# A change to a kernel

A Trainium2 kernel in raw Bass. Each change is traced through the code before it is run; then its result is given, and at the end why.

## The inputs

From the reference program:

~~~python
D_MODEL = 1024
BATCH = 1
SEQ = 512
DEPTH = 2
CHUNK = 64
N_MIXERS = 2
N_MLSTM = (DEPTH + 1) // 2
N_DIFF = DEPTH // 2
M_HEADS = 4
M_DK = D_MODEL // M_HEADS
M_DV = D_MODEL // M_HEADS
M_CONV = 4
M_IN_COLS = 2 * M_HEADS * M_DK + 2 * M_HEADS * M_DV + 2 * M_HEADS
D_HEADS = 8
D_HD = D_MODEL // (2 * D_HEADS)
D_VD = 2 * D_HD
D_IN_COLS = 3 * D_HEADS * D_VD
Q_BLOCK = 128
REL_BUCKETS = 32
REL_MAX_DIST = 128
D_FF = 2816
FFN_CONV = 3
LN_EPS = 1e-5
DEEPNORM_ALPHA = (2.0 * DEPTH) ** 0.25
DEEPNORM_BETA = (8.0 * DEPTH) ** -0.25
CTX_LEN = 256
GRID_W = 64
HEAD_DIM = 64
N_HEADS = D_MODEL // HEAD_DIM
CONV_CH = D_MODEL // 2
FOURIER_CH = D_MODEL // 2
FOURIER_GROUP = 64
CONV_WIDTH = 3
WIN_ROWS = 8
WIN_COLS = 16
D_FF_2 = 4 * D_MODEL
N_MOD = 6
EPS = 1e-6
_drawn_inputs = setup_inputs
def setup_inputs(seed=0):
    out = dict(first_inputs(seed))
    for name, value in second_inputs(seed + 1).items():
        if name != "x":
            out[name + "_2"] = value
    return out
def setup_inputs(seed=0):
    import zlib
    import numpy as np
    out = dict(_drawn_inputs(seed))
    spreads = {}
    factors = {'m_conv_b': 8.0,
     'm_norm_g': 8.0,
     'd_norm_g': 8.0,
     'f_conv_b': 5.436,
     'ctx_2': 24.464,
     'norm_mix_g_2': 5.683,
     'norm_mlp_g_2': 37.688,
     'na_q_g_2': 200.0,
     'na_k_g_2': 200.0,
     'na_rpb_2': 200.0,
     'c_ctx_2': 8.0,
     'na_w_qkv_2': 8.0,
     'na_w_out_2': 8.0}
    for name, (base, spread) in spreads.items():
        noise = np.random.default_rng([zlib.crc32(name.encode()), seed]).standard_normal(out[name].shape)
        drawn = base * np.exp(spread * noise) if base else spread * noise
        out[name] = __import__('jax').numpy.asarray(drawn.astype(out[name].dtype))
    for name, factor in factors.items():
        out[name] = (out[name] * factor).astype(out[name].dtype)
    return out
~~~

## The kernel

This version passes the check below. Parts that the changes do not touch are left out, as marked.

~~~python
from contextlib import ExitStack
import numpy as np
import concourse.bass as bass
from concourse import mybir
F32 = mybir.dt.float32
F32R = mybir.dt.float32r
ALU = mybir.AluOpType
ACT = mybir.ActivationFunctionType
AX = mybir.AxisListType.X
ds = bass.ds
P = 128
D = 1024
KT = D // P
T = 512
C = 256
TC = T + C
HALF_TC = TC // 2
FF = 2816
FT = FF // P
MLP_GROUPS = 4
ALPHA = 4.0 ** 0.25
LAMBDA_INIT = 0.8 - 0.6 * float(np.exp(-0.3))
MH, DK = 4, 256
DH, DHD = 8, 64
NH, NHD = 16, 64
GRID = 64
ROWS = T // GRID
WIN = 16
MASKED = -1e30
NA_KEY0 = (0, 64, 192, 256)
NA_MASK = (0, 1, 1, 2)
NA_VTILES = (0, 64, 128, 192, 256, 320, 384)
LN_SHIFT = (1, 1, 4, 1)
LN_TILES = (((), (0, 1), (2,), (3,), (4,), (5,), (6,), (7,)),) * 2 + \
# ... lines 35 to 41 stand in the diff
        nonlocal j0
        groups = ADA_GROUPS.get(ada, (0, n // 4))
        phases.append(dict(kind=kind, n=n, layer=layer, src=src, fill=fill, nk=nk, ctx=ctx, ada=ada, groups=groups,
                           j0=j0, seen=kinds.get(kind, 0), **more))
        j0 += n
        kinds[kind] = kinds.get(kind, 0) + n
# ... lines 48 to 57 stand in the diff
            up_ada, down_ada = ada[2 * g:2 * g + 2]
            add("up", 2 * tiles, layer, "u", u_fill, ada=up_ada, group=g)
            add("down", KT, layer, "h", h_fill, nk=tiles, ada=down_ada, group=g, last=g == 2, gate=5)
            h_fill += tiles
        return h_fill
    h = ffn(0, 8, 0, (40, 48, 56, 72, 80, None))
    add("vt", 8, 1, "u", 16, ada=88)
    add("qkd", 16, 1, "u", 16)
    add("res", 8, 1, "o", 8, gate=2)
    h = ffn(1, 24, h, (96, 104, 112, 128, 136, None))
    add("ab", 16, 2, "u", 32, ctx=True)
    add("res2", 8, 2, "o", 16, ctx=True, gate=2)
    def mlp(layer, u_fill, h_fill, ctx, ada=None):
        for g in range(MLP_GROUPS):
            up_ada, down_ada = (ada + 16 * (g - 1), ada + 16 * (g - 1) + 8) if ada and g else (None, None)
            add("mlp_up", KT, layer, "u", u_fill, ctx=ctx, ada=up_ada, group=g)
            add("down", KT, layer, "h", h_fill, ctx=ctx, ada=down_ada, group=g, last=g == 3, gate=5)
            h_fill += KT
        return h_fill
    h = mlp(2, 40, h, True, ada=144)
    add("na_q", 8, 3, "u", 48)
    add("na_k", 8, 3, "u", 48, ctx=True)
    add("na_v", 8, 3, "u", 48)
    add("res2", 8, 3, "o", 24, gate=2)
    mlp(3, 56, h, False)
    assert adas[-1] == NADA
    return phases, j0
NADA = 4 * 48
PHASES, NJ = plan()
def columns():
    at, n = {}, 0
# ... lines 89 to 92 left out
        at[name] = (n, n + width)
# ... lines 94 to 98 left out
def flat(ap):
    return ap.rearrange("p a n -> p (a n)")
# ... lines 101 to 133 left out
def build(nc, a, out):
    with ExitStack() as stack:
        sem_made = {}
        def S(name):
            if name not in sem_made:
                sem_made[name] = stack.enter_context(nc.semaphore(name))
            return sem_made[name]
        KB = 1024
# ... lines 142 to 146 left out
        A_U = A_Y + 24 * KB
        A_W = A_U + 48 * KB
        A_RAW = A_W + 32 * KB
        A_ADA = A_RAW + 8 * KB
        A_T = A_ADA + 8 * KB
        A_C = A_T + 6 * KB
        def at(name, shape, offset, dtype=F32):
            return nc.alloc_sbuf_tensor_at(name, [P] + shape, dtype, offset=offset)
        XT = at("XT", [KT, T], A_X)
        CT = at("CT", [KT, C], A_CT)
        Hh = at("Hh", [KT, TC], A_B, F32R)
        Hl = at("Hl", [KT, TC], A_B + 24 * KB, F32R)
        TG = at("TG", [2, T], A_Y + 16 * KB)
        TA2 = at("TA2", [2, T], A_Y + 20 * KB)
        Uh = at("Uh", [KT, TC], A_U, F32R)
        Ul = at("Ul", [KT, TC], A_U + 24 * KB, F32R)
        U1h = at("U1h", [KT, T], A_U, F32R)
        U1l = at("U1l", [KT, T], A_U + 16 * KB, F32R)
        ZS = at("ZS", [TC], A_U)
        CSQ = at("CSQ", [C], A_U + 4 * KB)
        WH = at("WH", [4, KT, P], A_W, F32R)
        WL = at("WL", [4, KT, P], A_W + 16 * KB, F32R)
# ... lines 169 to 174 stand in the diff
        TT = at("TT", [2, TC], A_T)
        UF = at("UF", [KT, TC], A_Y)
        SQ = at("SQ", [KT, T], A_U + 32 * KB)
        OH = at("OH", [KT, T], A_B, F32R)
        OL = at("OL", [KT, T], A_B + 16 * KB, F32R)
        o = A_C
        IDENT = at("IDENT", [P], o); o += 512
        MEAN = at("MEAN", [P], o); o += 512
        HALF = at("HALF", [P], o); o += 512
        TRI = at("TRI", [P], o); o += 512
        PRM = at("PRM", [NPRM], o); o += (4 * NPRM + 31) // 32 * 32
        MOD = at("MOD", [NADA, 2], o); o += 8 * NADA
        AD = at("AD", [4, 2], o); o += 32
        G2 = at("G2", [KT, 2], o); o += 64
        B2 = at("B2", [KT, 2], o); o += 64
        GATE = at("GATE", [KT, 2], o); o += 64
        COLS = at("COLS", [32], o); o += 128
        FLOOR = at("FLOOR", [16], o); o += 64
        SS = at("SS", [32], o); o += 128
        RSC = at("RSC", [32], o); o += 128
        SM = at("SM", [64], o); o += 256
        assert o <= nc.sbuf_usable_end, (o, nc.sbuf_usable_end)
        QK = at("QK", [16, T], A_B)
        VX = at("VX", [4, MH, DK + 2], A_B + 32 * KB)
        OS = at("OS", [KT, T], A_B + 49 * KB)
        GW = at("GW", [KT, P], A_B)
        GWh = at("GWh", [KT, P], A_B + 4 * KB, F32R)
        GWl = at("GWl", [KT, P], A_B + 8 * KB, F32R)
        GR = at("GR", [8, T], A_B + 32 * KB)
        GM = at("GM", [3, T], A_B + 65 * KB)
        SEL = nc.alloc_sbuf_tensor_at("SEL", [4, 4, P], F32, offset=A_U + 40 * KB)
        HN = at("HN", [4, D], A_U)
        WT = at("WT", [4, T], A_U + 16 * KB)
        PT = at("PT", [2, 4, T], A_U + 24 * KB)
        QD = at("QD", [16, T], A_B)
# ... lines 210 to 248 left out
        BANK = [PAIR[b // 2][:, b % 2 * T:(b % 2 + 1) * T] for b in range(4)]
        BANK += [stack.enter_context(nc.psum_tensor(f"bank{b}", [P, T], F32)) for b in range(4, 8)]
        def banks_of(p):
            if p["kind"] == "res" and p["layer"] == 1:
                return (0, 1, 2, 3)
            return (0, 1, 4, 7) if p["layer"] < 2 else (0, 1)
        VT_BANKS = ((0, 1, 4, 5), (6, 7, 0, 1))
# ... lines 256 to 281 left out
        phases, njobs = PHASES, NJ
        E_READY = {"u": "u_ready", "h": "h_ready", "o": "o_ready"}
        def gate_of(tile, w=0):
            return GATE[:, ds(tile, 1), w:w + 1].rearrange("p a b -> p (a b)")
        def brings_ada(p, i):
            return p["ada"] is not None and (p["ada"] not in ADA_GROUPS or p["groups"][0] <= i < p["groups"][1])
        def peeled(p):
            return p["j0"] == 0 or (p["seen"] == 0 and p["kind"] in ("v", "up", "na_k", "na_v", "res"))
# ... lines 290 to 293 left out
        NA_J_END = next((p["j0"] for p in PHASES if first(p, "res2", 3)))
# ... lines 295 to 297 left out
        for p in PHASES:
            if p["kind"] in ("res", "res2") or (p["kind"] == "down" and p["group"] == 0):
                gates += 1
                p["gates"] = gates
                if p["layer"] < 2:
                    p["ybase"] = yb
                    yb += p["n"]
            if p["kind"] == "up":
                p["hbase"] = hb
                hb += p["n"] // 2
            if p["kind"] == "mlp_up":
                p["hbase"] = hb
                hb += p["n"]
            if p["kind"] == "res2" or (p["kind"] == "down" and p["last"] and p["layer"] == 2):
                p["sqbase"] = sqb
                sqb += p["n"]
        def norm_after(p):
            if p["kind"] == "res" or (p["kind"] == "down" and p["last"] and p["layer"] < 2):
                return "ln", 2 * p["layer"] + (p["kind"] == "down"), False
            if p["kind"] == "res2":
                return "rms", 2 * (p["layer"] - 2) + 1, p["layer"] == 2
            if p["kind"] == "down" and p["last"] and p["layer"] == 2:
                return "rms", 2, True
            return None
# ... lines 322 to 327 stand in the diff
        D_J0 = next(p["j0"] for p in PHASES if p["kind"] == "qkd")
        D_RES = D_J0 + 16
        D_N = DH * 4
        F_J_END = next(p["j0"] for p in PHASES if first(p, "res2", 2))
        @block.sync
        def _(sp):
            sp.dma_start(CB[:, 0], a["cb"][0]).then_inc(S("cb_land"), 16)
            def load_raw(j, s):
                at_least(sp, S("lo_done"), j - 1)
                sp.dma_start(RAW[:, s], a["wst"][ds(j, 1)].rearrange("a p k n -> (a p) k n"))\
                    .then_inc(S(f"raw_land{s}"), 16)
            def load_ada(j, s):
                at_least(sp, S("ada_done"), j - 1)
                sp.dma_start(ADA[:, s], a["ast"][ds(j, 1)].rearrange("a p n -> (a p) n")).then_inc(S(f"ada_land{s}"), 16)
            for j in range(16):
                at_least(sp, S("ada_done"), j - 7)
                sp.dma_start(ADA0[:, j % 8], a["ast"][j]).then_inc(S(f"ada_begin{j % 8}"), 16)
                if j == 1:
                    sp.dma_start(PRM[:], a["prm"]).then_inc(S("prm_land"), 16)
                if j == 3:
                    sp.dma_start(GW[:], a["gw"]).then_inc(S("gw_land"), 16)
                if j == 7:
                    sp.dma_start(XT[:], a["xt"]).then_inc(S("x_land"), 16)
                if j in (10, 12):
                    load_raw(j // 2 - 5, j // 2 - 5)
            for dst, name in ((IDENT, "ident"), (MEAN, "mean"), (HALF, "half"), (TRI, "tri")):
                sp.dma_start(dst[:], a[name]).then_inc(S("const_land"), 16)
            pending = None
            for n, p in enumerate(phases):
                def body(i, p=p, ada_before=None):
                    for u in range(4):
                        if not (p["j0"] == 0 and is_first(i) and u < 2):
                            load_raw(i * 4 + (p["j0"] + u), u % 2)
                        if ada_before is not None:
                            load_ada(ada_before + u, u % 2)
                        elif not is_first(i) and brings_ada(p, i - 1):
                            load_ada(i * 4 + (p["ada"] - 4 - 4 * p["groups"][0] + u), u % 2)
                body(0, ada_before=pending)
                if p["ada"] in ADA_GROUPS:
# ... lines 367 to 371 left out
                pending = p["ada"] + 4 * (p["groups"][1] - p["groups"][0]) - 4 if brings_ada(p, p["n"] // 4 - 1) else None
            if pending is not None:
# ... lines 374 to 378 left out
        def norm_pool(pool, p):
            idx = 2 * p["layer"] + (p["kind"] == "down")
            for t in range(KT):
                if idx == 3:
                    pool.wait_ge(S("x_sq0"), t + 1)
                else:
                    pool.wait_ge(S("u_ready"), 8 * UFILL[idx] + KT)
# ... lines 386 to 401 left out
        def _(pool):
            def lo(j, s4, s2):
                pool.wait_ge(S("hi_done"), j + 1)
                pool.tensor_tensor(WL[:, s4], RAW[:, s2], WH[:, s4].bitcast(F32), ALU.subtract)\
# ... lines 406 to 442 left out
            for n, p in enumerate(phases):
                def body(i, p=p):
                    for u in range(4):
                        lo(i * 4 + (p["j0"] + u), u, u % 2)
                if p["kind"] == "qkd":
                    diff_pool()
                if p["kind"] == "qkd" or first(p, "res", 1):
                    before = p
                    continue
                for u in range(3):
                    lo(p["j0"] + u, u, u % 2)
                idx = ends_in_ln(before) if before is not None else None
                if idx == 3:
                    norm_pool(pool, before)
                for k, what in enumerate((("ab", 2), ("mlp_up", 2), ("na_q", 3))):
# ... lines 458 to 461 left out
                lo(p["j0"] + 3, 3, 1)
                if idx is not None and idx != 3:
# ... lines 464 to 468 left out
        def ffn_gelu(act, j, half):
            act.wait_ge(S("bank_read"), j + 1)
            act.activation(TG[:, half], TG[:, half], ACT.Gelu).then_inc(S("gelu_done"), 1)
        def ffn_hi(act, tile, pair, half):
            act.wait_ge(S("ffn_prod"), pair + 1)
            act.activation(flat(Hh[:, ds(tile, 1), 0:T]), TA2[:, half], ACT.Copy).then_inc(S("h_hi"), 1)
# ... lines 475 to 477 left out
        def ffn_lo(dve, tile, pair, half):
            dve.wait_ge(S("h_hi"), pair + 1)
            dve.tensor_tensor(flat(Hl[:, ds(tile, 1), 0:T]), TA2[:, half], flat(Hh[:, ds(tile, 1), 0:T]).bitcast(F32),
# ... lines 481 to 518 left out
        def head_norm_act(act, i, u, s0):
# ... lines 520 to 522 left out
            act.activation(NSQ[:, 0:w], flat(src[:, ds(i * 4 + u, 1), 0:w]), ACT.Square).then_inc(S("n_sq"), 1)
# ... lines 524 to 545 left out
        def shift_values(act, half):
            at_least(act, S("nv_dve"), 3 * half)
            act.sem_inc(S("bank_read"), 4)
# ... lines 549 to 551 left out
        def neighbourhood_act(act):
# ... lines 553 to 565 left out
            for i in range(NA_N):
# ... lines 567 to 572 left out
                act.activation(flat(PTN[:, i % 2]), JUNK[:], ACT.Copy).then_inc(S("n_pt"), 1)
# ... lines 574 to 581 left out
        def after_act(act, p, ln_act, rms_act, steps):
            what = norm_after(p)
            is_last = p is phases[-1]
            if what is None:
# ... lines 586 to 593 left out
        def _(act):
            steps = Steps(act, S("act_step"))
            def round_hi(j, u):
                at_least(act, S("pe_job"), j - 3)
                act.wait_ge(S(f"raw_land{u % 2}"), j // 2 * 16 + 16)
                act.activation(WH[:, u], RAW[:, u % 2], ACT.Copy).then_inc(S("hi_done"), 1)
            def diff_act(residual):
                act.wait_ge(S("u_ready"), 24)
# ... lines 602 to 605 left out
                def copy_job(j, dst, scale=1.0):
                    act.wait_ge(S("pe_job"), j + 1)
                    act.activation(dst, BANK[j % 2][:], ACT.Copy, scale=scale).then_inc(S("bank_read"), 1)
# ... lines 609 to 650 left out
            def round_next(i, p, u):
                c = p["j0"] + u + 3
# ... lines 653 to 659 left out
                act.activation(WH[:, c % 4], RAW[:, c % 2], ACT.Copy).then_inc(S("hi_done"), 1)
# ... lines 661 to 668 left out
            for t in range(KT):
                act.activation(U1h[:, t], XT[:, t], ACT.Identity, bias=B2[:, t, 0:1], scale=G2[:, t, 0:1]).then_inc(S("u_hi"), 1)
# ... lines 671 to 676 left out
            def ln_act(p, idx):
# ... lines 678 to 682 left out
                for t in range(KT):
# ... lines 684 to 687 left out
                    else:
                        act.activation(U1h[:, t], XT[:, t], ACT.Identity, bias=B2[:, t, 0:1], scale=G2[:, t, 0:1])\
                            .then_inc(S("u_hi"), 1)
                        act.activation(UF[:, t, 0:T], XT[:, t], ACT.Identity, bias=B2[:, t, 0:1], scale=G2[:, t, 0:1])\
                            .then_inc(S("uf_done"), 1)
            def rms_act(k, ctx):
# ... lines 694 to 701 left out
                for t in range(KT):
                    act.wait_ge(S("rms_normed"), 8 * k + t + 1)
                    act.activation(Uh[:, t, 0:T], UF[:, t, 0:T], ACT.Identity, bias=B2[:, t, 0:1]).then_inc(S("u_hi"), 1)
# ... lines 705 to 721 left out
            def epilogue(i, p, u):
                bank_out(i, p, u)
                if ends_in_ln(p) is not None:
                    shifted_squares(ends_in_ln(p), i, u)
            def bank_out(i, p, u):
                kind = p["kind"]
                j = i * 4 + (p["j0"] + u)
# ... lines 729 to 731 left out
                if kind == "qk":
                    act.wait_ge(S("bank_read"), j + 1)
                    act.activation(flat(QK[:, ds(jl, 1)]), TT[:, u % 2, 0:T], ACT.Silu).then_inc(S("silu_done"), 1)
                elif kind == "v":
                    act.wait_ge(S("pe_job"), j + 1)
                    at_least(act, S("v_turned" + kind), jj - 1)
                    act.activation(TT[:, u % 2, 0:T], bank[:], ACT.Copy).then_inc(S("bank_read"), 1)
                elif kind == "na_v":
                    values_act(act, i, u)
                elif kind == "gate_o":
                    act.wait_ge(S("pe_job"), j + 1)
                    act.activation(flat(OS[:, ds(jl, 1)]), bank[:], ACT.Sigmoid).then_inc(S("bank_read"), 1)
                elif kind == "vt":
                    if u == 3:
                        act.wait_ge(S("pe_job"), j + 1)
                        for b in range(4):
                            act.activation(VD[:, b, i * T:(i + 1) * T], BANK[VT_BANKS[i][b]][:], ACT.Copy).then_inc(S("bank_read"), 1)
# ... lines 749 to 760 left out
                elif kind == "mlp_up":
# ... lines 762 to 768 left out
                    act.wait_ge(S("bank_read"), j + 1)
                    act.activation(flat(Hh[:, ds(jl, 1), 0:w]), TT[:, u % 2, 0:w], ACT.Copy).then_inc(S("h_hi2"), 1)
                elif kind == "res" or (kind == "down" and p["group"] == 0 and p["layer"] < 2):
# ... lines 772 to 774 left out
                    act.activation(TT[:, u % 2, 0:T], bank[:], ACT.Copy, scale=gate_of(jl)).then_inc(S("bank_read"), 1)
                elif kind == "res2" or (kind == "down" and p["last"] and p["layer"] == 2):
# ... lines 777 to 780 left out
                    act.activation(TT[:, 1, 0:T], flat(XT[:, ds(jl, 1)]), ACT.Square).then_inc(S("x_sq"), 1)
                    if p["ctx"]:
                        act.wait_ge(S("bank_read"), j + 1)
                        at_least(act, S("c_sum"), sq)
                        act.activation(TT[:, 1, T:TC], flat(CT[:, ds(jl, 1)]), ACT.Square).then_inc(S("c_sq"), 1)
                elif kind == "ab":
                    act.wait_ge(S("pe_job"), j + 1)
                    if u == 0:
                        at_least(act, S("ab_prod"), i)
                        act.activation(AXT[:, 0:T], bank[:], ACT.Copy)
                        act.activation(AXT[:, T:TC], cbank, ACT.Copy).then_inc(S("bank_read"), 1)
                    elif u == 2:
                        act.wait_ge(S("bank_read"), j + 1)
                        act.activation(flat(OH2[:, ds(i, 1), 0:T]), ACV[:, 1:1 + T], ACT.Copy)
                        act.activation(flat(OH2[:, ds(i, 1), T:TC]), ACV[:, T + 2:T + 2 + C], ACT.Copy).then_inc(S("ab_hi"), 1)
                    elif u == 3:
                        act.activation(flat(FTT[:, ds(i, 1), 0:T]), bank[:], ACT.Copy)
                        act.activation(flat(FTT[:, ds(i, 1), T:TC]), cbank, ACT.Copy).then_inc(S("bank_read"), 1)
                elif kind in ("na_q", "na_k"):
# ... lines 800 to 802 left out
                    if kind == "na_q":
                        ins = act.activation(flat(QN[:, ds(jl, 1)]), bank[:], ACT.Copy)
                    else:
                        act.activation(flat(KN[:, ds(jl, 1), C:TC]), bank[:], ACT.Copy)
                        ins = act.activation(flat(KN[:, ds(jl, 1), 0:C]), cbank, ACT.Copy)
                    ins.then_inc(S("bank_read"), 1)
                    if kind == "na_k":
                        head_norm_act(act, i, u, 0)
            for n, p in enumerate(phases):
                if p["kind"] in ("v", "vt", "gate_o", "down", "ab", "na_q", "na_k", "na_v"):
                    act.wait_ge(S("bank_read"), p["j0"])
                if p["ada"] == 96:
# ... lines 815 to 817 left out
                if first(p, "down", 2):
                    act.wait_ge(S("u_ready"), 48)
# ... lines 820 to 822 left out
                if p["ada"] == 144:
# ... lines 824 to 833 left out
                if first(p, "res", 0):
                    act.wait_ge(S("pe_job"), p["j0"])
# ... lines 836 to 854 left out
                if first(p, "res2", 2):
                    act.wait_ge(S("pe_job"), p["j0"])
# ... lines 857 to 875 left out
                if p is phases[-1]:
                    rounds(act, n_rounds - 1, body)
                    body(n_rounds - 1)
                elif p["kind"] in ("vt", "na_v") or ends_in_ln(p) is not None and not first(p, "res", 1):
                    body(0)
                    body(1)
                elif first(p, "res", 1):
# ... lines 883 to 885 left out
                if p["kind"] == "up":
                    ffn_gelu(act, p["j0"] + p["n"] - 1, 1)
                    ffn_hi(act, p["n"] // 2 - 1, (p["seen"] + p["n"]) // 2 - 1, 1)
                after_act(act, p, ln_act, rms_act, steps)
        def turn_out(pe, src, count, ready, done, banks, free):
            for t in range(KT):
                if t >= len(banks):
                    pe.wait_ge(S(free), t - len(banks) + 1)
                for b in range(4):
                    pe.wait_ge(S(ready), count(t, b))
                    mm = pe.transpose(BANK[banks[t % len(banks)]][:, b * P:(b + 1) * P], src[:, b, t * P:(t + 1) * P], IDENT[:])
                mm.then_inc(S(done), 1)
        def mlstm_pe(pe):
            pe.wait_ge(S("bank_read"), 32)
# ... lines 900 to 911 left out
            for h in range(MH):
                if h >= 2:
                    pe.wait_ge(S("m_arg"), 4 * (h - 1))
                elif h == 1:
                    pe.wait_ge(S("gate_cols"), 1)
                else:
                    pe.wait_ge(S("sel_land"), 16)
                pe.matmul(BANK[6 + h % 2][:], SEL[0:4, h], GM[0:4, 0], start=True, stop=True).then_inc(S("m_mb"), 1)
                for s in range(4):
                    if h >= 1:
                        pe.wait_ge(S("m_pt"), 4 * (h - 1) + s + 1)
                    for kk in range(2):
                        mm = pe.matmul(BANK[s][:, 0:T - P * s], QK[:, 8 + 2 * h + kk, s * P:(s + 1) * P],
                                       QK[:, 2 * h + kk, s * P:T], start=kk == 0, stop=kk == 1)
                    mm.then_inc(S("m_score"), 1)
                if h >= 1:
                    av(h - 1)
            av(MH - 1)
            turn_out(pe, HN, lambda t, b: 4 * (t // 2) + b + 1, "m_scaled", "m_back", (4, 5, 6, 7), "m_out")
        def values_pe(pe, p):
            for j in range(8):
                half, i = divmod(j, 4)
# ... lines 934 to 948 stand in the diff
                j, half = D_J0 + 2 * t + b // 2, b % 2
                if half == 0:
                    pe.wait_ge(S("lo_done"), j + 1)
                    pe.wait_ge(S("bank_read"), j - 1)
                for k in range(4 * half, 4 * half + 4):
                    for m, (w, x) in enumerate(((WH, U1h), (WH, U1l), (WL, U1h))):
                        mm = pe.matmul(BANK[j % 2][:], w[:, j % 4, k], x[:, k], start=k == 0 and m == 0, stop=k == KT - 1 and m == 2)
                if half == 1:
                    mm.then_inc(S("pe_job"), 1)
            def residual(k, us):
                pe.wait_ge(S("o_ready"), 8 + k + 1)
                for u in us:
                    if k == 0:
                        pe.wait_ge(S("lo_done"), D_RES + u + 1)
                        if u < 2:
                            pe.wait_ge(S("bank_read"), D_RES - 1 + u)
                        else:
                            pe.wait_ge(S("d_out"), u + 3)
                    for m, (w, x) in enumerate(((WH, OH), (WH, OL), (WL, OH))):
                        mm = pe.matmul(BANK[u][:], w[:, u, k], x[:, k], start=k == 0 and m == 0, stop=k == KT - 1 and m == 2)
                    if k == KT - 1:
                        mm.then_inc(S("pe_job"), 1)
            def scores(it):
                h, b = divmod(it, 4)
                if b == 0:
                    pe.wait_ge(S("bank_read"), D_J0 + 2 * h + 2)
# ... lines 975 to 980 left out
            def turn(it):
# ... lines 982 to 985 left out
                for s in range(b + 1):
                    mm = pe.transpose(BANK[6][:, s * P:(s + 1) * P], PD[:, it % 2, s * P:(s + 1) * P], IDENT[:])
# ... lines 988 to 997 left out
            def turn_back(h):
# ... lines 999 to 1003 left out
                for b in range(4):
                    mm = pe.transpose(BANK[D_BACK[h]][:, b * P:(b + 1) * P], OD[:, h % 2, b], IDENT[:])
# ... lines 1006 to 1026 left out
        def fourier_pe(pe):
            pe.wait_ge(S("bank_read"), F_J_END)
# ... lines 1029 to 1049 left out
        def na_scores(pe, i):
# ... lines 1051 to 1061 left out
            for m, (qs, ks) in enumerate(((QNh[:, t % 2], KNh[:, na_keys(t % 2, b)]), (QNh[:, t % 2], KNl[:, na_keys(t, b)]),
# ... lines 1063 to 1067 left out
        def na_values_pe(pe, p, head_norm):
            for j in range(8):
                half, i = divmod(j, 4)
                pe.wait_ge(S("lo_done"), N_V + j + 1)
                for g, (kk, b) in enumerate([(kk, b) for kk in range(2) for b in ((0, 2, 5, 4, 1, 3) if j else (2, 3, 5, 4, 0, 1))]
                                            if i < 3 else
                                            [(kk, b) for b in range(6) for kk in range(2)]):
                    k = 2 * i + kk
# ... lines 1076 to 1081 left out
                    if j == 0 and kk == 0 and b < 4:
                        pe.wait_ge(S("bank_read"), N_V - b // 2)
                    if j == 7 and (kk, b) == (0, 5):
# ... lines 1085 to 1088 left out
                    for m, (x, w) in enumerate(((Uh, WH), (Ul, WH), (Uh, WL))):
                        mm = pe.matmul(BANK[b][:], x[:, k, tok], flat(w[:, i, 4 * kk:4 * kk + 4]),
# ... lines 1091 to 1094 left out
        def neighbourhood_pe(pe):
            def turn(i):
                for c in range(2):
# ... lines 1098 to 1102 left out
                    for s in range(4):
                        mm = pe.transpose(BANK[2 + c][:, s * P:(s + 1) * P], ZP[:, i % 3, c, s * P:(s + 1) * P], IDENT[:])
                    mm.then_inc(S("n_turned"), 1)
            def av(i):
# ... lines 1107 to 1117 left out
                for s, tile in enumerate((7, 8, v0, v1)):
# ... lines 1119 to 1123 left out
            def spread(t):
# ... lines 1125 to 1129 left out
                for b in range(4):
                    for c in range(2):
                        mm = pe.matmul(BANK[5][64 * c:64 * c + 64, b * P:(b + 1) * P], RB[:, 2 * b + c], IDENT[:],
# ... lines 1133 to 1146 left out
        def _(pe):
            pe.wait_ge(S("gate_lo"), 1)
            for k in range(KT):
                pe.wait_ge(S("u_ready"), k + 1)
                for m, (w, x) in enumerate(((GWh, U1h), (GWh, U1l), (GWl, U1h))):
                    mm = pe.matmul(BANK[2][:], w[:, k], x[:, k, 0:T], start=k == 0 and m == 0, stop=k == KT - 1 and m == 2)
            mm.then_inc(S("gates_pe"), 1)
            def v_turn(i, p, u):
                kind = p["kind"]
                j = i * 4 + (p["j0"] + u)
                jj = i * 4 + (p["seen"] + u)
                pe.wait_ge(S("bank_read"), j + 1)
                at_least(pe, S("v_out"), jj - 1)
                for b in range(4):
                    mm = pe.transpose(BANK[5 + u % 2][:, b * P:(b + 1) * P], TT[:, u % 2, b * P:(b + 1) * P], IDENT[:])
                mm.then_inc(S("v_turned" + kind), 1)
            def head_norm_pe(i, p, u):
# ... lines 1164 to 1167 left out
                mm = pe.matmul(BANK[6 if isv or u % 4 == 3 else 4][:], HALF[:], NSQ[:, 0:T], start=True, stop=True)
                if isv:
                    mm = pe.matmul(BANK[7][:, 0:C], HALF[:], NSQ[:, T:TC], start=True, stop=True)
# ... lines 1171 to 1175 left out
            def side_by_side(p):
                xh, xl = (U1h, U1l) if p["layer"] < 2 else (Uh, Ul)
                for u in range(2):
                    pe.wait_ge(S("lo_done"), p["j0"] + u + 1)
                pe.wait_ge(S("bank_read"), p["j0"])
                w0 = HALF_TC if p["ctx"] else T
                def first_half(k):
                    pe.wait_ge(S("u_hi"), p["fill"] + k + 1)
                    for u in range(2):
                        for w in (WH, WL):
                            pe.matmul(halves(p, u)[0], w[:, u, k], xh[:, k, 0:w0], start=k == 0 and w is WH, stop=False)
                    pe.wait_ge(S("u_ready"), p["fill"] + k + 1)
                    for u in range(2):
                        mm = pe.matmul(halves(p, u)[0], WH[:, u, k], xl[:, k, 0:w0], start=False, stop=k == KT - 1)
                        if k == KT - 1 and not p["ctx"]:
                            mm.then_inc(S("pe_job"), 1)
                def second_half(k):
                    pe.wait_ge(S("uc_ready"), p["fill"] - 32 + k + 1)
                    for u in range(2):
                        for m, (w, x) in enumerate(((WH, xh), (WH, xl), (WL, xh))):
# ... lines 1196 to 1205 left out
            def stream(i, p):
# ... lines 1207 to 1209 left out
                for u in range(2 if after_norm else 0, 4):
                    j = i * 4 + (p["j0"] + u)
                    pe.wait_ge(S("lo_done"), j + 1)
                    at_least(pe, S("bank_read"), j + 1 - len(banks_of(p)))
                    ready = S(E_READY[p["src"]])
                    xh, xl = {"u": (U1h, U1l) if p["layer"] < 2 else (Uh, Ul), "h": (Hh, Hl),
# ... lines 1216 to 1218 left out
                    for k in range(p["nk"]):
                        if k == 5 and p["kind"] == "na_k" and not (u == 0 and is_first(i)):
                            head_norm_pe(i, p, u - 1)
                        pe.wait_ge(ready, p["fill"] + k + 1)
                        st, en = k == 0, k == p["nk"] - 1
                        for m, (w, x) in enumerate(((WH, xh), (WH, xl), (WL, xh))):
# ... lines 1225 to 1228 left out
                                mm = pe.matmul(bank_of(p, u)[:], w[:, u, k], x[:, k, 0:T], start=st and m == 0, stop=en and m == 2)
                    mm.then_inc(S("pe_job"), 1)
                    idx = ends_in_ln(p)
                    if idx is not None and 4 * i + u == LN_SHIFT[idx]:
                        pe.wait_ge(S("z_sum"), 2 * idx + 1)
                        pe.matmul(BANK[5][:], MEAN[:], XT[:, 0], start=True, stop=True).then_inc(S("mean_sum"), 1)
                    if p["kind"] == "v" and not (u == 0 and is_first(i)):
                        v_turn(i, p, u - 1)
            def token_sums(bank, c0, squares, start, stop):
                n = squares.shape[-1] // P
                for b in range(n):
                    mm = pe.matmul(bank[:, c0 + b:c0 + b + 1], squares[:, b * P:(b + 1) * P], MEAN[:, 0:1],
                                   start=start and b == 0, stop=stop and b == n - 1)
                return mm
            def widen(bank, c0, tiles, done):
                for b in range(tiles):
                    ident, scale = bass.broadcast_tensor_aps(IDENT[:], SM[:, c0 + b:c0 + b + 1])
                    mm = pe.matmul(bank[:, b * P:(b + 1) * P], scale, ident, start=True, stop=True)
                mm.then_inc(S(done), 1)
            def widen_tokens(n):
                pe.wait_ge(S("token_scale"), n)
                widen(BANK[2] if n < 5 else BANK[4], 56, 4, "scale_wide")
# ... lines 1251 to 1262 stand in the diff
                token_sums(by_token, 0, SQ[:, 7], False, True).then_inc(S("var_sum"), 1)
                pe.matmul(rest[:], MEAN[:], ZS[:, 0:T], start=True, stop=True).then_inc(S("mean_sum"), 1)
# ... lines 1265 to 1271 stand in the diff
                if ctx:
                    pe.wait_ge(S("c_sum"), 8 * k)
                    token_sums(BANK[3], 0, ZS[:, T:TC], True, True).then_inc(S("cs_sum"), 1)
                widen_tokens(5 + k)
                if ctx:
                    widen_context(k)
            for n, p in enumerate(phases):
                if first(p, "v", 0):
                    pe.wait_ge(S("const_land"), 16 * 4)
                    pe.wait_ge(S("gate_rows"), 1)
                    for q in range(2):
                        for b in range(4):
                            mm = pe.transpose(BANK[2][:, 16 * q + 4 * b:16 * q + 4 * b + 4], GM[0:4, 1 + q, b * P:(b + 1) * P],
                                              IDENT[0:4, 0:4])
                    mm.then_inc(S("gate_cols_pe"), 1)
                if first(p, "res", 0):
                    mlstm_pe(pe)
                if p["kind"] == "vt":
                    values_pe(pe, p)
                    continue
                if p["kind"] == "qkd":
                    diff_pe(pe)
# ... lines 1294 to 1301 left out
                if first(p, "res", 1):
                    stream(1, p)
                elif ends_in_ln(p) is not None:
# ... lines 1305 to 1311 left out
                if what and what[0] == "ln":
                    ln_pe(what[1])
                    if what[1] == 3 and p is not phases[-1]:
# ... lines 1315 to 1323 left out
                elif what and p is not phases[-1]:
                    rms_pe(what[1], what[2])
        @block.vector
        def _(dve):
# ... lines 1328 to 1369 left out
            def u_lo():
                for t in range(KT):
                    dve.wait_ge(S("uf_done"), t + 1)
                    dve.tensor_tensor(U1l[:, t], UF[:, t, 0:T], U1h[:, t].bitcast(F32), ALU.subtract).then_inc(S("u_ready"), 1)
# ... lines 1374 to 1400 left out
            def conv(dst, bank, taps, weight, bias, begun=False):
# ... lines 1402 to 1408 left out
                ins.then_inc(S("bank_read"), 1)
            def sum_x(jl):
                link(dve.tensor_tensor(ZS[:, 0:T], ZS[:, 0:T], flat(XT[:, ds(jl, 1)]), ALU.add))
            def shift(i, p, u):
                idx, jl = ends_in_ln(p), 4 * i + u
# ... lines 1414 to 1440 left out
            def residual_begin(i, p, u):
                jl = i * 4 + u
                dve.wait_ge(S("bank_read"), i * 4 + (p["j0"] + u + 1))
                dve.scalar_tensor_tensor(out=flat(XT[:, ds(jl, 1)]), in0=flat(XT[:, ds(jl, 1)]), scalar=ALPHA, in1=TT[:, u % 2, 0:T],
                                         op0=ALU.mult, op1=ALU.add).then_inc(S("y_used"), 1)
                if p["kind"] == "res":
                    dve.wait_ge(S("y_used"), i * 4 + (p["ybase"] + u + 1))
                    shift(i, p, u)
            def residual(i, p, u, bank, cbank):
                jl, j = i * 4 + u, i * 4 + (p["j0"] + u)
                dve.wait_ge(S("pe_job"), j + 1)
                ins = dve.scalar_tensor_tensor(out=flat(XT[:, ds(jl, 1)]), in0=bank[:], scalar=gate_of(jl),
                                               in1=flat(XT[:, ds(jl, 1)]), op0=ALU.mult, op1=ALU.add)
                if p["ctx"]:
                    if "sqbase" in p:
                        ins.then_inc(S("x_tile"), 1)
                    ins = dve.scalar_tensor_tensor(out=flat(CT[:, ds(jl, 1)]), in0=cbank, scalar=gate_of(jl, 1),
                                                   in1=flat(CT[:, ds(jl, 1)]), op0=ALU.mult, op1=ALU.add)
                ins.then_inc(S("bank_read"), 1)
                dve.wait_ge(S("bank_read"), j + 1)
# ... lines 1461 to 1471 left out
            def epilogue(i, p, u):
                kind = p["kind"]
                j = i * 4 + (p["j0"] + u)
# ... lines 1475 to 1478 left out
                if kind == "qk":
# ... lines 1480 to 1502 left out
                elif kind == "mlp_up":
# ... lines 1504 to 1509 left out
                    ins.then_inc(S("bank_read"), 1)
                    dve.wait_ge(S("h_hi2"), jj + 1)
                    dve.tensor_tensor(flat(Hl[:, ds(jl, 1), 0:w]), TT[:, u % 2, 0:w], flat(Hh[:, ds(jl, 1), 0:w]).bitcast(F32),
                                      ALU.subtract).then_inc(S("h_ready"), 1)
                elif kind == "res" or (kind == "down" and p["group"] == 0 and p["layer"] < 2):
# ... lines 1515 to 1523 left out
                elif kind == "ab":
                    if u == 1:
                        dve.wait_ge(S("pe_job"), j + 1)
                        dve.wait_ge(S("bank_read"), j)
                        link(dve.tensor_tensor(APR[:, 1:1 + T], AXT[:, 0:T], bank[:], ALU.mult))
                        dve.tensor_tensor(APR[:, T + 2:T + 2 + C], AXT[:, T:TC], cbank, ALU.mult).then_inc(S("bank_read"), 1)
                        dve.wait_ge(S("bank_read"), j + 1)
# ... lines 1531 to 1537 left out
                    elif u == 2:
                        dve.wait_ge(S("pe_job"), j + 1)
                        link(dve.tensor_tensor(ACV[:, 1:1 + T], ACV[:, 1:1 + T], bank[:], ALU.mult))
                        dve.tensor_tensor(ACV[:, T + 2:T + 2 + C], ACV[:, T + 2:T + 2 + C], cbank, ALU.mult)\
                            .then_inc(S("bank_read"), 1)
                        dve.wait_ge(S("ab_hi"), i + 1)
                        link(dve.tensor_tensor(flat(OL2[:, ds(i, 1), 0:T]), ACV[:, 1:1 + T],
                                               flat(OH2[:, ds(i, 1), 0:T]).bitcast(F32), ALU.subtract))
                        link(dve.tensor_tensor(flat(OL2[:, ds(i, 1), T:TC]), ACV[:, T + 2:T + 2 + C],
                                               flat(OH2[:, ds(i, 1), T:TC]).bitcast(F32), ALU.subtract))
                        dve.sem_inc(S("o_ready"), 1)
            def head_norm_dve(i, u, s0):
# ... lines 1550 to 1552 left out
                tile = flat(src[:, ds(i * 4 + u, 1), 0:w])
# ... lines 1554 to 1588 left out
            def links(p):
                kind = p["kind"]
                ends = kind == "res" or (kind == "down" and p["last"] and p["layer"] < 2)
                return {"qk": 3 * 4, "up": 4, "ab": 4 + 3, "na_k": 4}.get(kind, 4 if ends else 0)
            def before_res(p):
                dve.wait_ge(S("ada_evac"), 12 * p["layer"] + 2 * p["gate"] + 2)
                if p["layer"] < 2 and (p["kind"] == "down" or p["layer"] == 1):
                    dve.wait_ge(S("x_done"), 8 * (2 * p["layer"] + (p["kind"] == "down")))
                w = 2 if p["layer"] == 2 else 1
                link(dve.tensor_scalar(GATE[:, :, 0:w], mod(p["layer"], p["gate"], 0, w), 1.0 if p["layer"] < 2 else 0.0, None, ALU.add))
                dve.sem_inc(S("gate_ready"), 1)
            def ln(p, idx, nxt):
                layer = p["layer"]
                dve.sem_inc(S("z_sum"), 1)
                if idx != 3:
                    if idx % 2 == 0:
                        ln_gains(layer, 3, idx)
                    else:
                        ln_gains(layer + 1, 0, idx)
                else:
                    dve.wait_ge(S("ctx_sq"), KT)
                    dve.tensor_reduce(CSQ[:], UF[:, :, T:TC].rearrange("p t n -> p n t"), AX, ALU.add).then_inc(S("dve_squares"), 1)
                dve.wait_ge(S("var_sum"), idx + 1)
                dve.wait_ge(S("d_square"), idx + 1)
                by_token, rest = (BANK[b] for b in LN_BANKS[idx][2:])
                link(dve.tensor_tensor(SM[:, 48:52], by_token[:, 0:4], SM[:, 44:48], ALU.subtract))
                dve.tensor_scalar(SM[:, 48:52], SM[:, 48:52], 0.0, None, ALU.max).then_inc(S("var_ready"), 1)
                def centre(t):
                    dve.tensor_tensor(XT[:, t], XT[:, t], rest[:], ALU.subtract).then_inc(S("centred"), 1)
# ... lines 1618 to 1631 stand in the diff
                        add_square(5)
                if idx != 3:
                    lo_one(UFILL[idx], KT - 1)
                else:
                    add_square(6)
                    add_square(7)
                    dve.sem_inc(S("dve_squares"), 1)
            def add_square(t):
                dve.wait_ge(S("x_sq0"), t + 1)
                link(dve.tensor_tensor(UF[:, 4, 0:T], UF[:, 4, 0:T], UF[:, t, 0:T], ALU.add))
            def token_scale(n, ctx=False):
                dve.wait_ge(S("token_root"), n)
                dve.reciprocal(SM[:, 56:60], SM[:, 48:52]).then_inc(S("token_scale"), 1)
                if ctx:
                    dve.wait_ge(S("ctx_root"), n - 4)
                    dve.reciprocal(SM[:, 60:62], SM[:, 52:54]).then_inc(S("ctx_scale"), 1)
                dve.wait_ge(S("scale_wide"), n)
            def lo_one(fill, t):
                dve.wait_ge(S("uf_done"), 8 * fill + t + 1)
                dve.tensor_tensor(U1l[:, t], UF[:, t, 0:T], U1h[:, t].bitcast(F32), ALU.subtract).then_inc(S("u_ready"), 1)
            def rms(k, layer, vec, idx, ctx):
                def low(t):
                    dve.wait_ge(S("u_hi"), 8 * (4 + k) + t + 1)
                    dve.scalar_tensor_tensor(out=Ul[:, t, 0:T], in0=UF[:, t, 0:T], scalar=B2[:, t, 0:1],
                                             in1=Uh[:, t, 0:T].bitcast(F32), op0=ALU.add, op1=ALU.subtract).then_inc(S("u_ready"), 1)
# ... lines 1657 to 1679 left out
            def mlstm_dve():
# ... lines 1681 to 1691 left out
                for h in range(MH):
# ... lines 1693 to 1696 left out
                    for s in range(4):
# ... lines 1698 to 1703 left out
                        dve.tensor_tensor(PT[:, h % 2, s, 0:P], PT[:, h % 2, s, 0:P], TRI[:], ALU.mult).then_inc(S("m_pt"), 1)
# ... lines 1705 to 1833 left out
            for n, p in enumerate(phases):
                if first(p, "res", 0):
# ... lines 1836 to 1851 left out
                if p["j0"] and p["kind"] in ("qk", "up", "mlp_up", "down", "res", "res2"):
                    dve.wait_ge(S("bank_read"), p["j0"])
                if "gates" in p:
                    before_res(p)
                if p["kind"] in ("res", "res2") or (p["kind"] == "down" and p["last"]):
                    link(dve.memset(ZS[:], 0.0))
                def body(i, p=p):
                    for u in range(4):
                        if brings_ada(p, i):
                            ada_job(i - p["groups"][0], p["ada"], u)
                        epilogue(i, p, u)
                    if brings_ada(p, i):
                        ada_out(i - p["groups"][0], p["ada"])
                if p["ada"] in (96, 144):
                    dve.wait_ge(S("cb_ready"), 3 if p["ada"] == 96 else 5)
# ... lines 1867 to 1870 left out
                if ends_in_ln(p) is not None or p["ada"] in ADA_GROUPS:
# ... lines 1872 to 1880 left out
                is_last = p is phases[-1]
# ... lines 1882 to 1896 left out
def jobs(w, row_tiles, col_tiles):
# ... lines 1898 to 1900 left out
    for i, c in enumerate(col_tiles):
# ... lines 1902 to 1911 left out
def layout(i):
# ... lines 1913 to 1993 left out
    for m, (b, off) in enumerate(((0, 128), (1, 64), (3, 0))):
# ... lines 1995 to 2013 left out
~~~

## The check

Each version is built for the chip and then run in the instruction-level simulator with its race detector on. The run must end, and the outputs must be finite and agree with the reference within bounds. A version can fail by a data race, a semaphore race, a deadlock, NaN or inf, wrong values, a read of memory that it has not written, or a refusal by the build. The simulator fills memory that was never written with NaN and refuses most reads of bytes that still belong to an earlier tile.

## Change 1, to the kernel above

~~~diff
--- before.py
+++ after.py
@@ -35,7 +35,7 @@
            (((), (), (), (), (0, 4, 1), (5, 2), (6, 3), (7,)), ((), (0, 1), (2,), (3,), (4,), (5,), (6,), (7,)))
 LN_BANKS = ((6, 3, 2, 3), (6, 3, 2, 3), (6, 7, 4, 3), (6, 3, 2, 0))
 NV_NORMS = ((0,), (1, 2), (3,), (4,), (5,), (6,), (7,), ())
-ADA_GROUPS = {40: (2, 4), 80: (0, 2), 96: (2, 4), 136: (0, 2)}
+ADA_GROUPS = {16: (2, 4), 40: (2, 4), 80: (0, 2), 96: (2, 4), 136: (0, 2)}
 def plan():
     phases, j0, kinds, adas = [], 0, {}, [16]
     def add(kind, n, layer, src, fill, nk=KT, ctx=False, ada=None, **more):
@@ -48,10 +48,10 @@
         if ada is not None:
             assert ada == adas[-1]
             adas.append(ada + 4 * (groups[1] - groups[0]))
-    add("qk", 16, 0, "u", 0)
-    add("v", 8, 0, "u", 0, ada=16)
-    add("gate_o", 8, 0, "u", 0, ada=24)
-    add("res", 8, 0, "o", 0, gate=2, ada=32)
+    add("qk", 16, 0, "u", 0, ada=16)
+    add("v", 8, 0, "u", 0, ada=24)
+    add("gate_o", 8, 0, "u", 0, ada=32)
+    add("res", 8, 0, "o", 0, gate=2)
     def ffn(layer, u_fill, h_fill, ada):
         for g in range(3):
             tiles = min(KT, FT - g * KT)
@@ -169,6 +169,7 @@
         RAW = at("RAW", [2, KT, P], A_RAW)
         ADA = at("ADA", [2, D], A_ADA)
         ADA0 = at("ADA0", [8, D], A_B + 16 * KB)
+        STEADY = at("STEADY", [T], A_C)
         CB = at("CB", [2, D], A_CT)
         CB2 = at("CB2", [2, D], A_Y)
         AJ = at("AJ", [D], A_Y + 8 * KB)
@@ -322,6 +323,7 @@
         def ends_in_ln(p):
             what = norm_after(p)
             return what[1] if what and what[0] == "ln" else None
+        LN_END = {ends_in_ln(p): p["j0"] + p["n"] for p in PHASES if ends_in_ln(p) is not None}
         def ln_slots(idx, u):
             n = sum(len(ts) for ts in LN_TILES[idx][:u])
             return list(enumerate(LN_TILES[idx][u], n))
@@ -934,15 +936,16 @@
                 pe.wait_ge(S("lo_done"), p["j0"] + j + 1)
                 for kk in range(2):
                     k = 2 * i + kk
-                    if half == 0:
-                        pe.wait_ge(S("u_ready"), p["fill"] + k + 1)
-                    for b in range(4):
-                        if half == 1 and k == 0 and b >= 2:
-                            pe.wait_ge(S("bank_read"), p["j0"] + b - 1)
-                        for m, (x, w) in enumerate(((U1h, WH), (U1l, WH), (U1h, WL))):
-                            mm = pe.matmul(BANK[VT_BANKS[half][b]][:], x[:, k, b * P:(b + 1) * P],
-                                           flat(w[:, i, 4 * kk:4 * kk + 4]),
-                                           start=k == 0 and m == 0, stop=k == KT - 1 and m == 2)
+                    for m, parts in enumerate((((U1h, WH), (U1h, WL)), ((U1l, WH),))):
+                        if half == 0:
+                            pe.wait_ge(S("u_ready" if m else "u_hi"), p["fill"] + k + 1)
+                        for b in range(4):
+                            if half == 1 and k == 0 and b >= 2 and m == 0:
+                                pe.wait_ge(S("bank_read"), p["j0"] + b - 1)
+                            for x, w in parts:
+                                mm = pe.matmul(BANK[VT_BANKS[half][b]][:], x[:, k, b * P:(b + 1) * P],
+                                               flat(w[:, i, 4 * kk:4 * kk + 4]),
+                                               start=k == 0 and m == 0 and w is WH, stop=k == KT - 1 and m == 1)
                 mm.then_inc(S("pe_job"), 1)
         def diff_pe(pe):
             def projection(t, b):
@@ -1251,12 +1254,18 @@
             def widen_context(k):
                 pe.wait_ge(S("ctx_scale"), k + 1)
                 widen(BANK[7], 60, 2, "ctx_wide")
+            def steady(n):
+                for _ in range(n):
+                    pe.matmul(BANK[0][:], MEAN[:], STEADY[:], start=True, stop=True)
             def ln_pe(idx):
                 by_token, rest = (BANK[b] for b in LN_BANKS[idx][2:])
+                pe.wait_ge(S("bank_read"), LN_END[idx] - 3)
+                steady(2)
                 pe.wait_ge(S("sq_add"), 5 * idx + 5)
                 token_sums(by_token, 0, SQ[:, 0], True, False)
                 pe.wait_ge(S("squared"), 8 * idx + 7)
                 token_sums(by_token, 0, SQ[:, 6], False, False)
+                steady(1)
                 pe.wait_ge(S("z_sum"), 2 * idx + 2)
                 token_sums(BANK[1], 0, ZS[:, 0:T], True, True).then_inc(S("d_sum"), 1)
                 pe.wait_ge(S("squared"), 8 * idx + 8)
@@ -1265,7 +1274,11 @@
                 if idx == 3:
                     pe.wait_ge(S("dve_squares"), 1)
                     token_sums(BANK[3], 0, CSQ[:], True, True).then_inc(S("cs_sum"), 1)
+                else:
+                    steady(1)
                 widen_tokens(idx + 1)
+                if idx != 3:
+                    steady(2)
             def rms_pe(k, ctx):
                 pe.wait_ge(S("x_sum"), 8 * k)
                 token_sums(BANK[5], 0, ZS[:, 0:T], True, True).then_inc(S("ms_sum"), 1)
@@ -1618,14 +1631,14 @@
                 dve.wait_ge(S("token_root"), idx + 1)
                 dve.reciprocal(SM[:, 56:60], SM[:, 48:52]).then_inc(S("token_scale"), 1)
                 dve.wait_ge(S("mean_sum"), 2 * idx + 2)
-                for t in range(4):
+                for t in range(2):
                     centre(t)
                 dve.wait_ge(S("scale_wide"), idx + 1)
                 for t in range(KT):
                     dve.wait_ge(S("centred"), 8 * idx + t + 1)
                     dve.tensor_tensor(XT[:, t], XT[:, t], BANK[2][:], ALU.mult).then_inc(S("normed"), 1)
-                    if t + 4 < KT:
-                        centre(t + 4)
+                    if t + 2 < KT:
+                        centre(t + 2)
                     if idx != 3 and t >= 1:
                         lo_one(UFILL[idx], t - 1)
                     if idx == 3 and t == 6:
~~~

### Trace

1. Hunks in order.
- H1: `ADA_GROUPS` gains `16: (2, 4)`.
- H2: `ada=16` moves to "qk", "v" takes 24, "gate_o" 32, "res" of layer 0 none; touches `adas`, `ada_evac`, `ada_done`, `CB`, `ADA`, `MOD`.
- H3: new SBUF tensor `STEADY`, `[P, T]` F32 at `A_C`.
- H4: new dict `LN_END`.
- H5: `values_pe` splits each k into a high part (waits on `u_hi`) and a low part (waits on `u_ready`); banks `VT_BANKS`, `start`/`stop` flags.
- H6: `steady(n)`, matmuls `MEAN` × `STEADY` into `BANK[0]`; `ln_pe` gains a `bank_read` wait, `steady(2)`, `steady(1)`.
- H7: further `steady(1)` and `steady(2)` for idx ≠ 3.
- H8: `centre` lookahead 4 → 2; `centred`, `XT`.

2. H1 and H2, the count. "qk" has groups (2, 4): 16 + 4·2 = 24. "v" with n = 8 has groups (0, 2): 32. "gate_o": 40. The first "up" asserts `ada == 40`, which holds. `adas[-1] == NADA` is unaffected.

3. H2, order on the queues. The sync queue loads ada jobs one round late. In "qk", `brings_ada(p, i - 1)` holds at i = 3, loading 12 + (16 − 4 − 8 + u) = 16..19. `pending` = 16 + 8 − 4 = 20, loaded in round 0 of "v". "v" then gives 24..27 at i = 1 and pending 28; "gate_o" gives 32..35 and pending 36, loaded in round 0 of "res". The jobs stay consecutive. Can the late load block? In round 3, `load_raw(12)` needs `lo_done` ≥ 11, which needs only PE jobs of rounds the vector engine has already released; the same lag served "v" before. `before_res` for "res" waits for `ada_evac` ≥ 12·0 + 2·2 + 2 = 6, which means 24 ada jobs, now finished by the end of "qk". That wait is met earlier than before. `ada_job` and the preamble's use of `CB` are left out.

4. H4. `ends_in_ln` is non-None for "res" and the last "down" of layers 0 and 1. "res" of layer 0 has j0 = 16 + 8 + 8 = 32, so `LN_END[0]` = 40, and the new wait is `bank_read` ≥ 37.

5. H3, the bytes of `STEADY`. 512 × 4 = 2048 bytes from `A_C`. `IDENT` is at +0, `MEAN` at +512, `HALF` at +1024, `TRI` at +1536, each 512 bytes, and `PRM` starts at +2048. `STEADY` covers exactly the four constants and adds no space.

6. Who writes those bytes? The loop `sp.dma_start(dst[:], a[name]).then_inc(S("const_land"), 16)` fills all four. The PE waits `pe.wait_ge(S("const_land"), 16 * 4)` at the first "v" phase, before any `ln_pe`. The read is therefore ordered after the DMAs and the bytes hold finite data.

7. Under which name? The writes go to `IDENT`, `MEAN`, `HALF`, `TRI`. Across the diff, `STEADY` appears twice: its allocation and the read in `steady`. It is a new name, so no left-out line can write it. The first read is `steady(2)` in `ln_pe(0)`, after `bank_read` ≥ 37. The simulator refuses most reads of bytes that still belong to an earlier tile, and these bytes were last written as four other tensors.

8. Do other overlays in this kernel change that reading? `Hh` over `QK` is written by `act.activation(flat(Hh[...]), ...)` before it is read. `U1h` over `ZS` is written by `act.activation(U1h[:, t], ...)`. `ZS` is written by `dve.memset(ZS[:], 0.0)`, `SEL` has its own `sel_land`. Every overlay whose writer is printed is written under its own name first. `STEADY` is read with no such write, so the first `steady` matmul reads bytes owned by `IDENT`, `MEAN`, `HALF` and `TRI`.

9. H6, legality. `MEAN` is [128, 128] F32 and `STEADY` [128, 512] F32, both in SBUF; the output is 512 F32 columns, one bank. The shape equals `pe.matmul(rest[:], MEAN[:], ZS[:, 0:T], ...)`. The build has no ground in these operands.

10. H6, is `BANK[0]` free? For idx 0, `banks_of` is (0, 1, 4, 7): jobs 36..39 use banks 0, 1, 4, 7. Job j's evacuation brings `bank_read` to j + 1, so 37 means job 36 has left bank 0. For idx 2, `banks_of` is (0, 1, 2, 3); job `LN_END` − 4 again uses bank 0. For idx 1 and 3 the last round is likewise u = 0 in bank 0. The wait closes the write against the scalar or vector reader.

11. idx 3 has `rest` = `BANK[0]` from `LN_BANKS[3]` = (6, 3, 2, 0). The two steady calls that run for idx 3 precede `pe.matmul(rest[:], MEAN[:], ZS[:, 0:T], start=True, ...)`. The Trainium skill, "PSUM — Partial Sum Buffer", states that matmuls start and complete in program order, so the mean lands last. The later calls are guarded by `idx != 3`, so `centre` never sees a steady write. For idx 0..2, `by_token` is bank 2, 2, 4 and `rest` bank 3: the `start=True` of a steady matmul clears bits only in bank 0, leaving the open `token_sums` group intact.

12. After `ln_pe`, the next phase opens bank 0 with `start=True` ("up", or `VT_BANKS[0][0]` in "vt" at k = 0, m = 0, `WH`), overwriting the steady output.

13. H5. Per bank and k the three products remain: `U1h·WH`, `U1h·WL`, `U1l·WH`. `start` fires once at k = 0, m = 0, `WH`; `stop` at k = 7, m = 1. Each b has its own bank, so the groups do not share bits. `u_hi` count: the preamble gives 8, `ln_act` idx 0 gives 16, idx 1 gives 17..24. "vt" has fill 16, so k = 0 waits for 17 and k = 7 for 24, matching the writes of `U1h[:, t]`. `rms` uses `8 * (4 + k) + t + 1`, i.e. 33 onward after idx 2's 25..32, which agrees. `U1l` is read only after `u_ready`. The half-1 `bank_read` wait still precedes each bank's first matmul. Banks 0, 1, 4, 5 at half 0 now start after `u_hi` ≥ 17, which follows the normalisation of tile 0; the norm there uses banks 2 and 3.

14. H8. `centre(0)`, `centre(1)` give `centred` 8·idx + 2. At t = 0 the wait needs +1 and `centre(2)` follows; t = 3 needs +4, issued at t = 1; t = 7 needs +8, issued at t = 5. Total is still 8. `rest` is read longer, up to t = 5. For idx 3 the next writer of bank 0 is `side_by_side` of "ab", and the call of its `u_hi` producer for that case is left out; for idx 2 bank 3 is not among the first banks written. No printed line shows a collision.

15. Weighing. The plan counts, the "vt" reorder, the bank 0 writes and the shorter lookahead each close on printed lines, apart from the left-out idx 3 path, which would come much later in the run. The read of `STEADY` is certain on every schedule and is met at the first layer norm: the tensor is never written under its name, and its bytes belong to the constants. The forecast is that the simulator refuses that read in `steady(2)` of `ln_pe(0)`.

Verdict before the run: it reads memory that it has not written, or goes out of bounds (chance of passing: 27 in 100).

### Result

The version read memory that it had not written, or went out of bounds.

~~~text
RuntimeError: Attempt to read data for sbuf tensor STEADY_66 (id: 23) accessed memory that's potentially conflicting with
  - IDENT_75 (line 154, 
~~~

## Trying a fix

Step 8 found it: `STEADY_66` (id 23) is the operand of `steady`, and `IDENT_75`, created through `at` (line 154), is an owner of its bytes; the list is cut there. `steady` has to read a constant under its written name, as `widen` reads `IDENT`.

~~~diff
--- before.py
+++ after.py
@@ -170,5 +170,4 @@
         ADA = at("ADA", [2, D], A_ADA)
         ADA0 = at("ADA0", [8, D], A_B + 16 * KB)
-        STEADY = at("STEADY", [T], A_C)
         CB = at("CB", [2, D], A_CT)
         CB2 = at("CB2", [2, D], A_Y)
@@ -1257,5 +1256,6 @@
             def steady(n):
                 for _ in range(n):
-                    pe.matmul(BANK[0][:], MEAN[:], STEADY[:], start=True, stop=True)
+                    for b in range(4):
+                        pe.matmul(BANK[0][:, b * P:(b + 1) * P], MEAN[:], IDENT[:], start=True, stop=True)
             def ln_pe(idx):
                 by_token, rest = (BANK[b] for b in LN_BANKS[idx][2:])
~~~

`IDENT` and `MEAN` are filled under their own names, and the PE waits for `const_land` 64 before any `ln_pe`. Four 128-column matmuls still cover the 512 columns of bank 0, where nothing accumulates, so each `start=True` is harmless. No semaphore count changes and an alias disappears. The remaining risk is what the first fault hid: ada jobs inside "qk", whose rounds are partly left out, the split in "vt", and the shorter `centre` lookahead. Their printed counts close, so passing is likely. Chance of passing: 84 in 100.

The patched version passed the check.

The run confirms that `steady` now reads written bytes: the patch removes the ownership fault that the simulator reported, and by the code the output in bank 0 is still discarded. By the code the old read was ordered after the DMAs and its product was never used, so the patch quiets the check and mends nothing that a chip would meet. It gives up the single 512-column matmul. Each of these becomes four 128-column ones, whose moving operand is `IDENT` in place of the four constants. The ada move, the "vt" split and the `centre` lookahead passed only together, and the patched version was not run on a chip.

## Why change 1 failed

The deciding rule comes from the check: the simulator refuses most reads of bytes that still belong to another tensor, even where the values are finite and the product is discarded.

Before the change no `STEADY` existed, and the printed DMAs and reads of the four constants used the same names.

By the code, only the checker objects: `pe.wait_ge(S("const_land"), 16 * 4)` precedes the read, and later `start=True` matmuls overwrite the output in bank 0. A chip run: not run.

The trace in hindsight. The forecast was right. Step 7 decided it, on the byte count of step 5. One phrase of step 13 is too wide: the half-1 `bank_read` wait has `b >= 2`, so it precedes the first matmul of banks 0 and 1 only, and banks 6 and 7 have no such wait before or after the change. Steps 3 and 14 rested on left-out lines (`ada_job`, the call of the `u_hi` producer for idx 3), and step 8 covered only overlays whose writers are printed. The patched version keeps the ada move, the reorder in `values_pe`, writes to bank 0 at the same places and the shorter `centre` lookahead, and it passes. That settles those doubts for the simulator, not for the chip. The trace named no second fault.

To carry over. When a change adds a tensor at a fixed SBUF offset over bytes that other tensors hold, check that some line writes it under the new name before its first read, even where the product is discarded. Reading the bytes through the name that their writer uses gives writer and reader the same tensor.
